# A change to a kernel

A Trainium2 kernel in raw Bass for eight cores. Each change is traced through the code before it is run; then its result is given, and at the end why.

## The inputs

From the reference program:

~~~python
D_MODEL = 1024
BATCH = 1
SEQ = 1024
DEPTH = 1
HEAD_DIM = 64
N_Q_HEADS = 8
N_KV_HEADS = 2
Q_PER_KV = N_Q_HEADS // N_KV_HEADS
ATTN_WIDTH = N_Q_HEADS * HEAD_DIM
KV_WIDTH = N_KV_HEADS * HEAD_DIM
WINDOW = 128
BLOCK = 128
N_BUCKETS = 32
MAX_DISTANCE = 128
CONV_WIDTH = D_MODEL - ATTN_WIDTH
CONV_GROUPS = 8
CONV_K = 3
IN_PROJ_WIDTH = ATTN_WIDTH + 2 * KV_WIDTH + 3 * CONV_WIDTH
D_FF = -(-8 * D_MODEL // (3 * 256)) * 256
N_MOD = 6
EPS = 1e-6
NEG_INF = -1e30
kernel_name = "hymba_swa_sink_shortconv_adaln_block"
_drawn_inputs = setup_inputs
def setup_inputs(seed: int = 0) -> dict:
    key = jax.random.key(seed)
    ks = jax.random.split(key, 20)
    f32 = jnp.float32
    n = lambda k, shape, scale: (jax.random.normal(k, shape, f32) * scale)
    return {
        "x": n(ks[0], (BATCH, SEQ, D_MODEL), 1.0),
        "c": n(ks[1], (BATCH, D_MODEL), 1.0),
        "rel_bias": n(ks[2], (N_BUCKETS, N_Q_HEADS), 0.5),
        "w_ada": n(ks[3], (DEPTH, D_MODEL, N_MOD * D_MODEL), D_MODEL ** -0.5),
        "b_ada": n(ks[4], (DEPTH, N_MOD * D_MODEL), 0.01),
        "g_norm1": 1.0 + n(ks[5], (DEPTH, D_MODEL), 0.02),
        "w_in": n(ks[6], (DEPTH, D_MODEL, IN_PROJ_WIDTH), D_MODEL ** -0.5),
        "sinks": n(ks[7], (DEPTH, N_Q_HEADS), 1.0),
        "conv_w": n(ks[8], (DEPTH, CONV_K, CONV_WIDTH), CONV_K ** -0.5),
        "g_attn_out": 1.0 + n(ks[9], (DEPTH, ATTN_WIDTH), 0.02),
        "g_conv_out": 1.0 + n(ks[10], (DEPTH, CONV_WIDTH), 0.02),
        "w_out": n(ks[11], (DEPTH, D_MODEL, D_MODEL), D_MODEL ** -0.5),
        "g_norm2": 1.0 + n(ks[12], (DEPTH, D_MODEL), 0.02),
        "w_gu": n(ks[13], (DEPTH, D_MODEL, 2 * D_FF), D_MODEL ** -0.5),
        "w_down": n(ks[14], (DEPTH, D_FF, D_MODEL), D_FF ** -0.5),
        "g_final": 1.0 + n(ks[15], (D_MODEL,), 0.02),
    }
def setup_inputs(seed=0):
    import zlib
    import numpy as np
    out = dict(_drawn_inputs(seed))
    spreads = {}
    factors = {'b_ada': 3.245,
     'g_norm1': 3.761,
     'sinks': 29.827,
     'g_attn_out': 69.672,
     'g_conv_out': 68.246,
     'g_norm2': 14.32,
     'g_final': 21.585}
    for name, (base, spread) in spreads.items():
        noise = np.random.default_rng([zlib.crc32(name.encode()), seed]).standard_normal(out[name].shape)
        drawn = base * np.exp(spread * noise) if base else spread * noise
        out[name] = __import__('jax').numpy.asarray(drawn.astype(out[name].dtype))
    for name, factor in factors.items():
        out[name] = (out[name] * factor).astype(out[name].dtype)
    return out
~~~

## The kernel

This version passes the check below. Parts that the changes do not touch are left out, as marked.

~~~python
from contextlib import ExitStack
import concourse.bass as bass
from concourse import mybir
CORES = 8
P = 128
SEQ = 1024
D = 1024
HEAD = 64
HQ = 8
HKV = 2
G = HQ // HKV
ATTN = HQ * HEAD
KVW = HKV * HEAD
CONV = D - ATTN
TAPS = 3
HALO = TAPS - 1
FF = 2816
BUCKETS = 32
WINDOW = 128
MAX_DISTANCE = 128
EPS = 1e-6
MASKED = -1e30
KC = D // P
HALF = 512
CC = CONV // P
AC = ATTN // P
FC = FF // P
FG = FF // (2 * P)
DIAGS = 2 * P
SHIFTS = 8
WINDOW_ROWS = P // 2 + SHIFTS
WINDOWS = DIAGS // SHIFTS - WINDOW_ROWS // SHIFTS + 1
TOK = 2 * P
TC = P + HALO
V_GN1, V_GN2 = 0, KC
V_GATTN = 2 * KC
V_GCONV = V_GATTN + AC
V_TAPS = V_GCONV + CC
V_BIAS = V_TAPS + TAPS * CC
V_SINK = V_BIAS + 6 * KC
V_SHIFT_BIAS, V_SCALE_BIAS, V_GATE_BIAS = V_BIAS, V_BIAS + 2 * KC, V_BIAS + 4 * KC
V_THERE = V_SINK + HQ
V_COLS = V_THERE + 2
SLOTS = 6
SLOT = KC * HALF
GATE_BESIDE = (0, 1)
GATES = [(2, 0), (2, 1), (5, 0), (5, 1)]
PAIRS = KC // 2
MOD_BLOCKS = 4
ORDER = [("mod", 0), ("mod", 1), ("mod", 2), ("kv",), ("q",), ("mod", 3)]
ORDER += [("conv", 0), ("conv", 1), ("conv", 2), ("gate", 0), ("wo", 0), ("wo", 1), ("gate", 1)]
ORDER += [("mod", PAIRS + pair) for pair in range(PAIRS - 1)]
ORDER += [("gu", 0), ("mod", 2 * PAIRS - 1)]
ORDER += [("gu", _g) for _g in range(1, FG)]
for _n in range(6):
    ORDER += [("wd", _n)] + [("gate", 2 + half) for half in range(2) if GATE_BESIDE[half] == _n]
N_CHUNKS = len(ORDER)
AT = {chunk: n for n, chunk in enumerate(ORDER)}
C_KV, C_Q = AT["kv",], AT["q",]
C_GU, C_LAST_MOD = AT["gu", 0], AT["mod", 2 * PAIRS - 1]
GU_AHEAD = 2
C_CONV = [AT["conv", n] for n in range(3)]
C_WO = [AT["wo", half] for half in range(2)]
WD_CHUNKS = [(half, first, (2,) * ((min(KC, FC - first)) // 2)) for half in range(2) for first in range(0, FC, KC)]
WD_CHUNKS[-1] = (*WD_CHUNKS[-1][:2], (2, 1, 1, 1, 1))
PARTS = [1] * N_CHUNKS
# ... lines 67 to 71 left out
PT = 2
PG = KC // PT
PLAIN = 1
PIECES = [(AT["gu", n], q * PARTS[AT["gu", n]] // PG, PT * q, PT) for n in range(FG) for q in range(PG)]
DOWN_FIRST = len(PIECES)
DOWN_PIECES = []
# ... lines 78 to 84 left out
DOWN_HALF = sum(piece[0] == 0 for piece in DOWN_PIECES)
GATE_PIECES = [next(_p for _p in range(DOWN_FIRST, len(PIECES)) if PIECES[_p][0] == AT["wd", _n]) for _n in GATE_BESIDE]
# ... lines 87 to 89 left out
HIGHS, LOWS = 6, 4
F32 = mybir.dt.float32
F32R = mybir.dt.float32r
ALU = mybir.AluOpType
ACT = mybir.ActivationFunctionType
AX = mybir.AxisListType
def hymba_block(nc, xs, cols, rowvecs, bias_tables, w_mod, w_gate, w_kv, w_q,
                w_conv, w_out, w_gu, w_down, out):
    ctx = ExitStack()
    with ctx:
        def sb(name, shape, dt=F32, stack=ctx):
            return stack.enter_context(nc.sbuf_tensor(name, shape, dt))
        def sem(name):
            return ctx.enter_context(nc.semaphore(name))
        ring = sb("ring", [P, SLOTS, SLOT])
        x2 = sb("x2", [P, 2, D])
        condb = sb("condb", [P, D])
        raw = sb("raw", [P, 2 * PAIRS + len(GATES), MOD_BLOCKS])
        gate = sb("gate", [P, 2, KC])
# ... lines 109 to 145 left out
            conv = sb("conv", [P, CC, P], F32, fa)
# ... lines 147 to 159 left out
        def flat(ap):
            return ap.rearrange("p a b -> p (a b)")
# ... lines 162 to 165 left out
        rtab = tables[:, 0:HQ]
        onehot = tables[:, HQ:HQ + DIAGS]
        windows = flat(mT[0:WINDOW_ROWS])[:, 0:WINDOWS * HQ]
        ps = ctx.enter_context(nc.psum_tensor("ps", [P, 8, HALF], F32))
        B_KV, B_Q, B_SCORES, B_CONV = 0, 1, (2, 4), (6, 7)
        B_PROBS, B_ATTN, B_RMS, B_G1, B_WO, B_X1T = (0, 2), 4, (5, 6), (0, 1), (2, 3), 4
        B_GAIN, B_WINDOWS, B_GU, B_HID, B_DOWN, B_G2 = 4, 7, (0, 1), (2, 3), (4, 5), (6, 7)
        B_COND, B_BIAS = 4, 6
        names = """cols_loaded rows_loaded table_loaded x_loaded
            c_loaded cond_spread condb_made
            const_made kz_cleared gain_spread gain_copied windows_made windows_copied bias_spread bias_copied bias_masked
            x_summed rooted mean_made x_scaled x_turned xT_copied
            gate_times gate_summed gate_dotted gate_column gate_spread mod_dotted mod_made gate_made h_made
            kv_done kv_copied q_done q_copied scores_done scores_read max_ready probs_ready den_ready probs_normed
            probs_turned pT_copied pv_done attn_squared attn_summed conv_done group_rooted
            c_copied conv_made conv_squared conv_summed m_attn_made m_conv_made wo_hi wo_lo m_hi m_lo
            out_done x1_made x1_inv x1_squared x1_scaled x1_turned h2_hi h2_lo
            w_hi w_lo piece_done silu_done hid_made hid_turned act_hi act_lo act_copied
            down_done x2_scaled x2_begun x2_made x2_squared x2_gained y_inv y_made y_made_v stored""".split()
        S = {n: sem(n) for n in names}
        loaded = [[sem(f"loaded{b}_{part}") for part in range(5)] for b in range(SLOTS)]
        def slot(n):
            return ring[:, n % SLOTS, :]
        def mod_block(i, b):
            return slot(AT["mod", i])[:, b * D:(b + 1) * D]
        def wait_loaded(engine, n, part=0):
            uses = sum(PARTS[m] > part for m in range(n % SLOTS, n + 1, SLOTS))
            engine.wait_ge(loaded[n % SLOTS][part], 16 * uses)
        block = ctx.enter_context(nc.Block())
        @block.sync
        def _(sp):
            def load(n, src, width, part=0, at=0):
                sp.dma_start(slot(n)[:, at:at + width], src).then_inc(loaded[n % SLOTS][part], 16)
            def block_of(src, at, width, tiles):
                return bass.AP(tensor=src.tensor, offset=src.offset + at * P * width, ap=[[tiles * width, P], [1, tiles * width]])
            def wait_slot(n):
                m = n - SLOTS
                if m == -1:
                    sp.wait_ge(S["windows_made"], 1)
                elif m >= 0 and ORDER[m][0] in ("gu", "wd"):
                    sp.wait_ge(S["w_lo"], sum(piece[0] <= m for piece in PIECES))
                elif m >= 0:
                    kind, *which = ORDER[m]
                    if kind == "kv":
                        sp.wait_ge(S["kv_done"], 1)
                    elif kind == "q":
                        sp.wait_ge(S["q_done"], 1)
                    elif kind == "conv":
                        sp.wait_ge(S["conv_done"], (4 * which[0] + 3) // 3 + 1)
                    elif kind == "wo":
                        sp.wait_ge(S["wo_lo"], PG * (which[0] + 1))
                    elif kind == "mod":
                        sp.wait_ge(S["mod_dotted"], MOD_BLOCKS * (which[0] + 1))
                    elif which[0] < 2:
                        sp.wait_ge(S["gate_summed"], MOD_BLOCKS * (which[0] + 1))
                    else:
                        sp.wait_ge(S["gate_dotted"], MOD_BLOCKS * (which[0] - 1))
            sp.dma_start(x2[:], xs).then_inc(S["x_loaded"], 16)
            for n, (kind, *which) in enumerate(ORDER):
                wait_slot(n)
                if kind == "gate":
                    if which[0] >= 2:
                        continue
                    src = w_gate[which[0]]
                elif kind == "wd":
                    half, first, tiles = WD_CHUNKS[which[0]]
                    at = 0
                    if which[0] in GATE_BESIDE:
                        wait_slot(n + 1)
                    for part, w in enumerate(tiles):
                        if which[0] in GATE_BESIDE:
                            load(n + 1, block_of(w_gate[ORDER[n + 1][1]], part, D, 1), D, part, part * D)
                        load(n, block_of(w_down, half * FC + first + at, HALF, w), w * HALF, part, at * HALF)
                        at += w
# ... lines 240 to 247 left out
                if n == 0:
                    sp.dma_start(col[:], cols).then_inc(S["cols_loaded"], 16)
                if n == C_LAST_MOD:
                    src = w_gu[0]
                    width = src.shape[1] // PARTS[C_GU]
                    for part in range(GU_AHEAD, PARTS[C_GU]):
                        load(C_GU, block_of(src, part, width, 1), width, part, part * width)
            sp.wait_ge(S["y_made_v"], 1)
            sp.dma_start(out[:, HALF:D], x2g[:, HALF:D]).then_inc(S["stored"], 16)
            sp.wait_ge(S["stored"], 32)
        @block.gpsimd
        def _(pool):
            pool.memset(ones[:], 1.0)
            pool.memset(ident[:], 0.0)
            pool.memset(mean4[:, 0:1], 4 * EPS)
            pool.drain()
            pool.affine_select(out=ident[:], in_=ident[:], compare_op=ALU.not_equal, fill=1.0, base=0,
                               pattern=[[-1, P]], channel_multiplier=1).then_inc(S["const_made"], 1)
            pool.memset(kz[:], 0.0).then_inc(S["kz_cleared"], 1)
            def mask_bias():
                pool.wait_ge(S["bias_copied"], 1)
                pool.affine_select(out=bias[:, :, P:TOK], in_=bias[:, :, 0:P], compare_op=ALU.is_gt, fill=MASKED, base=P - 1,
                                   pattern=[[0, HQ], [-1, P]], channel_multiplier=-1)
                pool.drain()
                pool.affine_select(out=bias[:, :, 0:P], in_=bias[:, :, 0:P], compare_op=ALU.is_ge, fill=MASKED, base=1 - P,
                                   pattern=[[0, HQ], [1, P]], channel_multiplier=1).then_inc(S["bias_masked"], 1)
            mask_bias()
            pool.wait_ge(S["condb_made"], 1)
            for j in range(2):
                for b in range(MOD_BLOCKS):
                    chunk = AT["gate", j]
                    wait_loaded(pool, chunk, b)
                    w = slot(chunk)[:, b * D:(b + 1) * D]
                    pool.tensor_tensor(w, w, condb[:], ALU.mult).then_inc(S["gate_times"], 1)
            c_ = X2_PARTS[0]
            pool.wait_ge(S["x2_scaled"], 1)
            pool.tensor_tensor(x2g[:, c_], x2g[:, c_], x1[:, c_], ALU.add).then_inc(S["x2_begun"], 1)
            pool.wait_ge(S["x2_squared"], 1)
            pool.tensor_tensor(x2g[:, c_], x2g[:, c_], row[:, 2, c_], ALU.mult).then_inc(S["x2_gained"], 1)
        @block.scalar
        def _(a):
            def take_root(n, src, width, part):
                a.activation(root[:, n:n + 1], src, ACT.Sqrt, scale=4.0 / width, bias=part).then_inc(S["rooted"], 1)
            a.dma_start(condb[0:1, :], rowvecs[:, D:2 * D]).then_inc(S["c_loaded"], 16)
            a.dma_start(tables, bias_tables).then_inc(S["table_loaded"], 16)
            a.dma_start(row[0:1, 2, :], rowvecs[:, 0:D]).then_inc(S["rows_loaded"], 16)
            a.wait_ge(S["cond_spread"], 1)
            a.activation(condb[:], flat(ps[:, B_COND:B_COND + 2, :]), ACT.Silu).then_inc(S["condb_made"], 1)
            a.wait_ge(S["const_made"], 1)
            a.activation(root[:, 0:1], mean4[:, 0:1], ACT.Sqrt)
            a.wait_ge(S["x_loaded"], 16)
            for t in range(2):
                a.activation(xT[:, 4 * t:4 * t + 4, :].rearrange("p k n -> p (k n)"), x2[:, t, :], ACT.Square,
                             accum_out=sumsq[:, t:t + 1]).then_inc(S["x_summed"], 1)
            a.drain()
            a.wait_ge(S["const_made"], 1)
            for t in range(2):
                take_root(t, sumsq[:, t:t + 1], D, mean4[:, 0:1])
            for t in range(2):
                a.wait_ge(S["x_turned"], t + 1)
                a.activation(xT[:, :, t * P:(t + 1) * P], ps[:, 2 * t:2 * t + 2, :].rearrange("p b (k n) -> p (b k) n", n=P),
                             ACT.Copy).then_inc(S["xT_copied"], 1)
            def make_gate(sub, half, bank):
                a.wait_ge(S["gate_spread"], 2 * sub + half + 1)
                a.activation(row[:, sub, half * HALF:(half + 1) * HALF], ps[:, bank, :], ACT.Copy).then_inc(S["gate_made"], 1)
            a.wait_ge(S["windows_made"], 1)
            a.activation(windows, ps[0:WINDOW_ROWS, B_WINDOWS, 0:WINDOWS * HQ], ACT.Copy).then_inc(S["windows_copied"], 1)
            a.wait_ge(S["gain_spread"], 1)
            a.activation(row[:, 2, :], flat(ps[:, B_GAIN:B_GAIN + 2, :]), ACT.Copy).then_inc(S["gain_copied"], 1)
            a.drain()
            def make_h(pair):
                a.wait_ge(S["mod_made"], pair + 1)
                for k in (2 * pair, 2 * pair + 1):
                    a.activation(hT[:, k, :], xT[:, k, :], ACT.Identity, scale=mod[:, 0, 1, k:k + 1],
                                 bias=mod[:, 0, 0, k:k + 1]).then_inc(S["h_made"], 1)
            make_h(0)
            a.wait_ge(S["bias_spread"], 1)
            a.activation(bias[:, :, 0:P].rearrange("p h (b s) -> p h b s", s=SHIFTS),
                         flat(ps[:, B_BIAS:B_BIAS + 2, :]).rearrange("p (s b h) -> p h b s", s=SHIFTS, h=HQ), ACT.Copy).then_inc(S["bias_copied"], 1)
            for pair in range(1, PAIRS):
                make_h(pair)
            a.wait_ge(S["kz_cleared"], 1)
            a.wait_ge(S["kv_done"], 1)
            for kv in range(HKV):
                r = slice(kv * HEAD, (kv + 1) * HEAD)
                a.activation(kz[r, kv, :], ps[r, B_KV, 0:TOK], ACT.Copy)
            a.activation(vtok[:].rearrange("p t n -> p (t n)"), ps[:, B_KV, TOK:2 * TOK], ACT.Copy).then_inc(S["kv_copied"], 1)
            a.wait_ge(S["q_done"], 1)
            a.activation(qT[:].rearrange("p j n -> p (j n)"), ps[:, B_Q, :], ACT.Copy).then_inc(S["q_copied"], 1)
            def exps(kv):
                a.wait_ge(S["max_ready"], kv + 1)
                for g in range(G):
                    a.activation(s[:, kv, g, :], s[:, kv, g, :], ACT.Exp, bias=negmax[:, kv, g:g + 1],
                                 accum_out=psums[:, kv, g:g + 1])
                a.activation(esink[:, kv, :], sinkarg[:, kv, :], ACT.Exp).then_inc(S["probs_ready"], 1)
            def normalise(kv):
                a.wait_ge(S["den_ready"], kv + 1)
                for g in range(G):
                    ins = a.activation(s[:, kv, g, :], s[:, kv, g, :], ACT.Copy, scale=rden[:, kv, g:g + 1])
                ins.then_inc(S["probs_normed"], 1)
            def copy_c(i):
                a.wait_ge(S["conv_done"], i + 1)
                if i >= 2:
                    a.wait_ge(S["conv_made"], i - 1)
                a.activation(gate_c[:, i % 2, :], ps[:, B_CONV[i % 2], 0:TC], ACT.Copy).then_inc(S["c_copied"], 1)
            def copy_pT(kv):
                a.wait_ge(S["probs_turned"], kv + 1)
                b = B_PROBS[kv]
                a.activation(pT[:, kv].rearrange("p c g q -> p (c g q)"), ps[:, b:b + 2, :].rearrange("p c n -> p (c n)"),
                             ACT.Copy).then_inc(S["pT_copied"], 1)
            def square_conv(i):
                a.wait_ge(S["conv_made"], i + 1)
                a.activation(sq[:, AC + i, :], conv[:, i, :], ACT.Square).then_inc(S["conv_squared"], 1)
            def sum_gate(j, b):
                a.wait_ge(S["gate_times"], MOD_BLOCKS * j + b + 1)
                w = slot(AT["gate", j])[:, b * D:(b + 1) * D]
                a.activation(w, w, ACT.Copy, accum_out=raw[:, 2 * PAIRS + j, b:b + 1]).then_inc(S["gate_summed"], 1)
            def high_wo(p):
                chunk, part = C_WO[p // PG], p % PG
                wait_loaded(a, chunk, part)
                a.activation(flat(wo_hi[:, p]), slot(chunk)[:, part * PT * HALF:(part + 1) * PT * HALF], ACT.Copy).then_inc(S["wo_hi"], 1)
            def high_m(n):
                a.wait_ge(S[("m_attn_made", "m_conv_made")[n]], 1)
                a.activation(flat(m2[:, 0, 4 * n:4 * n + 4, :]), flat(mT[:, 4 * n:4 * n + 4, :]), ACT.Copy).then_inc(S["m_hi"], 1)
            exps(0)
            exps(1)
            a.drain()
            normalise(0)
            normalise(1)
            a.activation(root[:, 4:5], mean4[:, 0:1], ACT.Sqrt)
            copy_c(0)
            copy_c(1)
            square_conv(0)
            copy_pT(0)
            copy_pT(1)
            square_conv(1)
            sum_gate(0, 0)
            sum_gate(0, 1)
            high_wo(0)
            high_wo(1)
            copy_c(2)
            sum_gate(0, 2)
            high_wo(2)
            high_wo(3)
            a.wait_ge(S["pv_done"], 2)
            a.activation(sq[:, 0:AC, :].rearrange("p j n -> p (j n)"), ps[:, B_ATTN, :], ACT.Square).then_inc(S["attn_squared"], 1)
            def root_group(n):
                a.wait_ge(S[("attn_summed", "conv_summed")[n]], 1)
                a.activation(norm[:, n, 0, :], ps[:, B_RMS[n], 0:P], ACT.Sqrt, scale=4.0 / (ATTN, CONV)[n], bias=mean4[:, 0:1]).then_inc(S["group_rooted"], 1)
            square_conv(2)
            root_group(0)
            sum_gate(0, 3)
            high_wo(4)
            copy_c(3)
            high_m(0)
            square_conv(3)
            high_wo(5)
            root_group(1)
            high_wo(6)
            high_wo(7)
            high_m(1)
            for b in range(MOD_BLOCKS):
                sum_gate(1, b)
            make_gate(0, 0, B_G1[0])
            make_gate(0, 1, B_G1[1])
            for half in range(2):
                a.wait_ge(S["x1_made"], half + 1)
                a.activation(ps[:, B_G1[half], :], x1[:, half * HALF:(half + 1) * HALF], ACT.Square,
                             accum_out=sumsq[:, 2 + half:3 + half]).then_inc(S["x1_squared"], 1)
            a.drain()
            a.wait_ge(S["mean_made"], 1)
            take_root(2, sumsq[:, 3:4], D, mean4[:, 1:2])
            a.wait_ge(S["x1_inv"], 1)
            for half in range(2):
                c_ = slice(half * HALF, (half + 1) * HALF)
                a.activation(x1n[:, c_], x1[:, c_], ACT.Copy, scale=inv[:, 2:3]).then_inc(S["x1_scaled"], 1)
            def make_h2(g):
                pair = slice(2 * g, 2 * g + 2)
                a.wait_ge(S["x1_turned"], g // 2 + 1)
                a.wait_ge(S["mod_made"], PAIRS + g + 1)
                for k in (2 * g, 2 * g + 1):
                    a.activation(h2_full[:, k, :], ps[:, B_X1T + k // 4, (k % 4) * P:(k % 4 + 1) * P], ACT.Identity,
                                 scale=mod[:, 1, 1, k:k + 1], bias=mod[:, 1, 0, k:k + 1])
                a.drain()
                a.activation(h2[:, 0, pair, :], h2_full[:, pair, :], ACT.Copy).then_inc(S["h2_hi"], 1)
            def high(p):
                chunk, part, first, tiles = PIECES[p]
                wait_loaded(a, chunk, part)
                if p >= HIGHS:
                    a.wait_ge(S["piece_done"], p - HIGHS + 1)
                a.activation(whi[:, p % HIGHS, 0:tiles, :].rearrange("p k n -> p (k n)"),
                             slot(chunk)[:, first * HALF:(first + tiles) * HALF], ACT.Copy).then_inc(S["w_hi"], 1)
            def silu(n):
                a.wait_ge(S["piece_done"], PG * (n + 1))
                if n >= 2:
                    a.wait_ge(S["hid_turned"], n - 1)
                a.activation(hid[:, n % 2, :], ps[:, B_GU[n % 2], 0:2 * P], ACT.Silu).then_inc(S["silu_done"], 1)
            def act_high(n):
                a.wait_ge(S["hid_turned"], n + 1)
                a.activation(act[:, 0, 2 * n:2 * n + 2, :].rearrange("p k n -> p (k n)"), ps[:, B_HID[n % 2], 0:2 * P], ACT.Copy).then_inc(S["act_hi"], 1)
            make_h2(0)
            make_h2(1)
# ... lines 450 to 469 left out
            a.wait_ge(S["hid_turned"], FG)
            a.activation(act_last[:].rearrange("p k n -> p (k n)"), ps[:, B_HID[(FG - 1) % 2], (2 - PLAIN) * P:2 * P], ACT.Copy).then_inc(S["act_copied"], 1)
            act_high(FG - 1)
            def square_x2(n):
                if n == 0:
                    a.wait_ge(S["x2_begun"], 1)
                else:
                    a.wait_ge(S["x2_made"], n)
                c_ = X2_PARTS[n]
                a.activation(flat(ps[:, B_GU[0]:B_GU[1] + 1, :])[:, c_], x2g[:, c_], ACT.Square,
                             accum_out=sumsq[:, X2_SUMS + n:X2_SUMS + n + 1]).then_inc(S["x2_squared"], 1)
            for p in range(DOWN_FIRST + 4, len(PIECES)):
                high(p)
# ... lines 483 to 494 left out
            a.wait_ge(S["y_inv"], 1)
            a.activation(x2g[:, 0:HALF], x2g[:, 0:HALF], ACT.Copy, scale=inv[:, 3:4]).then_inc(S["y_made"], 1)
            a.wait_ge(S["y_made"], 1)
            a.dma_start(out[:, 0:HALF], x2g[:, 0:HALF]).then_inc(S["stored"], 16)
        @block.vector
        def _(v):
            def inv_sqrt(n, dst, src, width, part, done=None):
                m4, g, w = (nwt[:, i:i + 1] for i in range(3))
                v.tensor_scalar(m4, src, -4.0 / width, part, ALU.mult, ALU.subtract)
                v.wait_ge(S["rooted"], n + 1)
                v.reciprocal(g, root[:, n:n + 1])
                v.drain()
                v.scalar_tensor_tensor(w, g, m4, g, ALU.mult, ALU.mult)
                v.drain()
                ins = v.scalar_tensor_tensor(dst, w, 3.0, g, ALU.add, ALU.mult)
                if done is not None:
                    ins.then_inc(done, 1)
                v.drain()
            v.wait_ge(S["const_made"], 1)
            for t in range(2):
                v.wait_ge(S["x_summed"], t + 1)
                inv_sqrt(t, inv[:, t:t + 1], sumsq[:, t:t + 1], D, mean4[:, 0:1])
                v.tensor_scalar(xn[:, t, :], x2[:, t, :], inv[:, t:t + 1], None, ALU.mult).then_inc(S["x_scaled"], 1)
            def dot(i, b):
                wait_loaded(v, AT["mod", i], b)
                w = mod_block(i, b)
                v.scalar_tensor_tensor(w, w, 1.0, condb[:], ALU.mult, ALU.mult, accum_out=raw[:, i, b:b + 1]).then_inc(S["mod_dotted"], 1)
            def finish_pair(sub, pair):
                i = sub * PAIRS + pair
                v.drain()
                for t in range(2):
                    k = 2 * pair + t
                    b, gain = V_SCALE_BIAS + sub * KC + k, (V_GN1, V_GN2)[sub] + k
                    v.scalar_tensor_tensor(mod[:, sub, 1, k:k + 1], raw[:, i, 2 * t:2 * t + 1], col[:, b:b + 1], col[:, gain:gain + 1], ALU.add, ALU.mult)
                b = V_SHIFT_BIAS + sub * KC + 2 * pair
                v.tensor_tensor(mod[:, sub, 0, 2 * pair:2 * pair + 2], raw[:, i, 1::2], col[:, b:b + 2], ALU.add).then_inc(S["mod_made"], 1)
            def dot_gate(j, b):
                chunk = AT["gate", j]
                wait_loaded(v, chunk, b)
                w = slot(chunk)[:, b * D:(b + 1) * D]
                v.scalar_tensor_tensor(w, w, 1.0, condb[:], ALU.mult, ALU.mult,
                                       accum_out=raw[:, 2 * PAIRS + j, b:b + 1]).then_inc(S["gate_dotted"], 1)
            def finish_gate(j):
                sub, half = divmod(j, 2)
                b = V_GATE_BIAS + sub * KC + 4 * half
                if sub == 0:
                    v.wait_ge(S["gate_summed"], MOD_BLOCKS * (j + 1))
                v.drain()
                v.tensor_tensor(gate[:, sub, 4 * half:4 * half + 4], raw[:, 2 * PAIRS + j, :], col[:, b:b + 4], ALU.add).then_inc(S["gate_column"], 1)
            def make_pair(sub, pair):
                for b in range(MOD_BLOCKS):
                    dot(sub * PAIRS + pair, b)
                finish_pair(sub, pair)
            v.wait_ge(S["condb_made"], 1)
            for b in range(MOD_BLOCKS):
                dot(0, b)
            v.wait_ge(S["cols_loaded"], 16)
            v.tensor_scalar(col[:, V_SCALE_BIAS:V_SCALE_BIAS + 2 * KC], col[:, V_SCALE_BIAS:V_SCALE_BIAS + 2 * KC], 1.0, None, ALU.add)
            finish_pair(0, 0)
            for pair in range(1, PAIRS):
                make_pair(0, pair)
            v.tensor_scalar(nsink[:], col[:, V_SINK:V_SINK + HQ], -1.0, None, ALU.mult)
            v.wait_ge(S["bias_masked"], 1)
            v.tensor_scalar(bias[:, :, P:TOK], bias[:, :, P:TOK], col[:, V_THERE + 1:V_THERE + 2], None, ALU.add)
            v.drain()
            def softmax(kv):
                heads = slice(kv * G, (kv + 1) * G)
                b = B_SCORES[kv]
                v.wait_ge(S["scores_done"], kv + 1)
                v.scalar_tensor_tensor(s[:, kv], ps[:, b:b + 2, :].rearrange("p b (g k) -> p (b g) k", g=2), HEAD ** -0.5,
                                       bias[:, heads, ::-1], ALU.mult, ALU.add).then_inc(S["scores_read"], 1)
                v.drain()
                v.tensor_reduce(top[:, kv, :], s[:, kv], AX.X, ALU.max)
                v.drain()
                v.scalar_tensor_tensor(negmax[:, kv, :], top[:, kv, :], -1.0, nsink[:, heads], ALU.mult, ALU.min)
                v.drain()
                v.tensor_tensor(sinkarg[:, kv, :], negmax[:, kv, :], col[:, V_SINK + kv * G:V_SINK + (kv + 1) * G],
                                ALU.add).then_inc(S["max_ready"], 1)
            def denominators(kv):
                v.wait_ge(S["probs_ready"], kv + 1)
                v.tensor_tensor(rden[:, kv, :], psums[:, kv, :], esink[:, kv, :], ALU.add)
                v.drain()
                v.reciprocal(rden[:, kv, :], rden[:, kv, :]).then_inc(S["den_ready"], 1)
            def gated_conv(i):
                bank, uu, yy = ps[:, B_CONV[i % 2], :], u[:, i % 2, :], y[:]
                v.wait_ge(S["c_copied"], i + 1)
                v.tensor_tensor(uu, bank[:, TC:2 * TC], gate_c[:, i % 2, :], ALU.mult)
                v.drain()
                v.tensor_scalar(uu[:, 0:HALO], uu[:, 0:HALO], col[:, V_THERE:V_THERE + 1], None, ALU.mult)
                v.drain()
                tap = V_TAPS + i
                v.tensor_scalar(yy, uu[:, 0:P], col[:, tap:tap + 1], None, ALU.mult)
                for j in range(1, TAPS):
                    v.drain()
                    v.scalar_tensor_tensor(yy, uu[:, j:j + P], col[:, tap + j * CC:tap + j * CC + 1], yy, ALU.mult, ALU.add)
                v.drain()
                v.tensor_tensor(conv[:, i, :], bank[:, 2 * TC:2 * TC + P], yy, ALU.mult).then_inc(S["conv_made"], 1)
            softmax(0)
            softmax(1)
            denominators(0)
            denominators(1)
            gated_conv(0)
            gated_conv(1)
            def group_norm(n, width):
                root_, m4, g, w = (norm[:, n, i, :] for i in range(4))
                v.wait_ge(S["group_rooted"], n + 1)
                v.tensor_scalar(m4, ps[:, B_RMS[n], 0:P], -4.0 / width, mean4[:, 0:1], ALU.mult, ALU.subtract)
                v.reciprocal(g, root_)
                v.drain()
                v.tensor_tensor(w, g, g, ALU.mult)
                v.drain()
                v.tensor_tensor(w, w, m4, ALU.mult)
                v.drain()
                v.scalar_tensor_tensor(w, w, 3.0, g, ALU.add, ALU.mult)
                v.drain()
                return w
            def merge_attn():
                w = group_norm(0, ATTN)
                for j in range(AC):
                    ins = v.scalar_tensor_tensor(mT[:, j, :], ps[:, B_ATTN, j * P:(j + 1) * P], col[:, V_GATTN + j:V_GATTN + j + 1], w, ALU.mult, ALU.mult)
                ins.then_inc(S["m_attn_made"], 1)
            def merge_conv():
                w = group_norm(1, CONV)
                for i in range(CC):
                    ins = v.scalar_tensor_tensor(mT[:, AC + i, :], conv[:, i, :], col[:, V_GCONV + i:V_GCONV + i + 1], w, ALU.mult, ALU.mult)
                ins.then_inc(S["m_conv_made"], 1)
            def low_wo(p):
                chunk, part = C_WO[p // PG], p % PG
                v.wait_ge(S["wo_hi"], p + 1)
                v.tensor_tensor(wo_lo[p], slot(chunk)[:, part * PT * HALF:(part + 1) * PT * HALF].rearrange("p (k n) -> p k n", n=HALF),
                                wo_hi[:, p], ALU.subtract).then_inc(S["wo_lo"], 1)
            def low_m(n):
                v.wait_ge(S["m_hi"], n + 1)
                k = slice(4 * n, 4 * n + 4)
                v.tensor_tensor(m2[:, 1, k, :], mT[:, k, :], m2[:, 0, k, :], ALU.subtract).then_inc(S["m_lo"], 1)
            low_wo(0)
            low_wo(1)
            gated_conv(2)
            low_wo(2)
            low_wo(3)
            merge_attn()
            finish_gate(0)
            low_wo(4)
            gated_conv(3)
            low_m(0)
            low_wo(5)
            merge_conv()
            low_wo(6)
            low_m(1)
            low_wo(7)
            make_pair(1, 0)
            finish_gate(1)
            for half in range(2):
                c_ = slice(half * HALF, (half + 1) * HALF)
                v.wait_ge(S["gate_made"], half + 1)
                v.wait_ge(S["out_done"], half + 1)
                v.tensor_tensor(x1[:, c_], ps[:, B_WO[half], :], row[:, 0, c_], ALU.mult)
                v.drain()
                v.tensor_tensor(x1[:, c_], x1[:, c_], x2[:, 1, c_], ALU.add).then_inc(S["x1_made"], 1)
                if half == 0:
                    make_pair(1, 1)
            v.wait_ge(S["x1_squared"], 1)
            v.tensor_scalar(mean4[:, 1:2], sumsq[:, 2:3], 4.0 / D, 4 * EPS, ALU.mult, ALU.add).then_inc(S["mean_made"], 1)
            v.drain()
            v.wait_ge(S["x1_squared"], 2)
            inv_sqrt(2, inv[:, 2:3], sumsq[:, 3:4], D, mean4[:, 1:2], S["x1_inv"])
            def low_h2(g):
                v.wait_ge(S["h2_hi"], g + 1)
                k = slice(2 * g, 2 * g + 2)
                v.tensor_tensor(h2[:, 1, k, :], h2_full[:, k, :], h2[:, 0, k, :], ALU.subtract).then_inc(S["h2_lo"], 1)
            def low(p):
                chunk, part, first, tiles = PIECES[p]
                v.wait_ge(S["w_hi"], p + 1)
                if p >= LOWS:
                    v.wait_ge(S["piece_done"], p - LOWS + 1)
                v.tensor_tensor(wlo[:, p % LOWS, 0:tiles, :].rearrange("p k n -> p (k n)"),
                                slot(chunk)[:, first * HALF:(first + tiles) * HALF],
                                whi[:, p % HIGHS, 0:tiles, :].rearrange("p k n -> p (k n)"), ALU.subtract).then_inc(S["w_lo"], 1)
# ... lines 673 to 682 left out
            def hidden(n):
                v.wait_ge(S["silu_done"], n + 1)
                v.tensor_tensor(hid[:, n % 2, :], ps[:, B_GU[n % 2], 2 * P:4 * P], hid[:, n % 2, :], ALU.mult).then_inc(S["hid_made"], 1)
            def act_low(n):
                v.wait_ge(S["act_hi"], n + 1)
                v.tensor_tensor(act[:, 1, 2 * n:2 * n + 2, :].rearrange("p k n -> p (k n)"), ps[:, B_HID[n % 2], 0:2 * P],
                                act[:, 0, 2 * n:2 * n + 2, :].rearrange("p k n -> p (k n)"), ALU.subtract).then_inc(S["act_lo"], 1)
# ... lines 690 to 696 left out
            def low_down(p):
                for half in range(2):
                    b = p - GATE_PIECES[half]
                    if 0 <= b < MOD_BLOCKS:
                        dot_gate(2 + half, b)
                        if b == MOD_BLOCKS - 1:
                            finish_gate(2 + half)
                low(p)
# ... lines 705 to 710 left out
            def scale_x2(n):
                c_ = X2_PARTS[n]
                if n == 0:
                    v.wait_ge(S["piece_done"], DOWN_FIRST + DOWN_HALF)
                else:
                    v.wait_ge(S["down_done"], 1)
                v.wait_ge(S["gate_made"], 3 + (n > 0))
                return v.tensor_tensor(x2g[:, c_], flat(ps[:, B_DOWN[0]:B_DOWN[1] + 1, :])[:, c_], row[:, 1, c_], ALU.mult)
            def add_x1(n):
                c_ = X2_PARTS[n]
                v.tensor_tensor(x2g[:, c_], x2g[:, c_], x1[:, c_], ALU.add).then_inc(S["x2_made"], 1)
# ... lines 722 to 733 left out
            v.wait_ge(S["x2_squared"], 2)
            v.scalar_tensor_tensor(mean4[:, 2:3], sumsq[:, X2_SUMS + 1:X2_SUMS + 2], 4.0 / D, mean4[:, 2:3], ALU.mult, ALU.add).then_inc(S["mean_made"], 1)
            v.drain()
            v.wait_ge(S["x2_squared"], 3)
            inv_sqrt(3, inv[:, 3:4], sumsq[:, X2_SUMS + 2:X2_SUMS + 3], D, mean4[:, 2:3], S["y_inv"])
            v.scalar_tensor_tensor(x2g[:, HALF:D], x2g[:, HALF:D], inv[:, 3:4], row[:, 2, HALF:D], ALU.mult, ALU.mult).then_inc(S["y_made_v"], 1)
        @block.tensor
        def _(pe):
# ... lines 742 to 745 left out
            ins.then_inc(S["cond_spread"], 1)
            def spread_gate(j, bank):
                sub, half = divmod(j, 2)
                pe.wait_ge(S["gate_column"], j + 1)
                for m in range(4):
                    k = 4 * half + m
                    ins = pe.matmul(ps[:, bank, m * P:(m + 1) * P], gate[:, sub, k:k + 1].to_broadcast([P, P]), ident[:], start=True, stop=True)
                ins.then_inc(S["gate_spread"], 1)
            for t in range(2):
                pe.wait_ge(S["x_scaled"], t + 1)
# ... lines 756 to 762 left out
            pe.wait_ge(S["rows_loaded"], 16)
            pe.wait_ge(S["condb_made"], 1)
            for b in range(2):
                ins = pe.matmul(ps[:, B_GAIN + b, :], ones[0:1, :], row[0:1, 2, b * HALF:(b + 1) * HALF], start=True, stop=True)
# ... lines 767 to 779 left out
            def add_kv(k):
                pe.wait_ge(S["h_made"], k + 1)
                ends = dict(stop=k == KC - 1, skip_group_check=True)
                pe.matmul(ps[:, B_KV, 0:TOK], kv[:, 0, k, :], hT[:, k, :], start=k == 0, **ends)
                for t in range(2):
                    ins = pe.matmul(ps[:, B_KV, TOK + t * KVW:TOK + (t + 1) * KVW], hT[:, k, t * P:(t + 1) * P], kv[:, 1, k, :], start=False, **ends)
                return ins
            def add_q(k):
                for j in range(AC):
                    ins = pe.matmul(ps[:, B_Q, j * P:(j + 1) * P], wq[:, j, k, :], hT[:, k, P:TOK], start=k == 0 and j == 0, stop=k == KC - 1, skip_group_check=True)
                return ins
# ... lines 791 to 798 left out
            add_q(KC - 1).then_inc(S["q_done"], 1)
            def conv_tile(i, first=0, last=3):
                if i >= 2 and first == 0:
                    pe.wait_ge(S["conv_made"], i - 1)
                for m in range(first, last):
                    tile = 3 * i + m
                    chunk = C_CONV[tile // 4]
                    wait_loaded(pe, chunk)
                    w = slot(chunk).rearrange("p (t k n) -> p t k n", t=4, k=KC)
                    width = P if m == 2 else TC
                    for k in range(KC):
                        ins = pe.matmul(ps[:, B_CONV[i % 2], m * TC:m * TC + width], w[:, tile % 4, k, :], hT[:, k, TOK - width:TOK],
                                        start=k == 0, stop=k == KC - 1)
                if last == 3:
                    ins.then_inc(S["conv_done"], 1)
            def turn_probs(kv_):
                pe.wait_ge(S["probs_normed"], kv_ + 1)
                for c_ in range(2):
                    for g in range(G):
                        ins = pe.transpose(ps[:, B_PROBS[kv_] + c_, g * P:(g + 1) * P], s[:, kv_, g, c_ * P:(c_ + 1) * P], ident[:])
                ins.then_inc(S["probs_turned"], 1)
            def pv(kv_):
                pe.wait_ge(S["pT_copied"], kv_ + 1)
                for c_ in range(2):
                    ins = pe.matmul(ps[kv_ * HEAD:(kv_ + 1) * HEAD, B_ATTN, :], vtok[:, c_, kv_ * HEAD:(kv_ + 1) * HEAD],
                                    pT[:, kv_, c_].rearrange("p g q -> p (g q)"), start=c_ == 0, stop=c_ == 1)
                ins.then_inc(S["pv_done"], 1)
            pe.wait_ge(S["kv_copied"], 1)
            pe.wait_ge(S["q_copied"], 1)
            pe.wait_ge(S["gain_copied"], 1)
            pe.wait_ge(S["bias_copied"], 1)
            for kv_ in range(HKV):
                for g in range(G):
                    ins = pe.matmul(ps[:, B_SCORES[kv_] + g // 2, (g % 2) * TOK:(g % 2 + 1) * TOK], qT[:, g, :], kz[:, kv_, :], start=True, stop=True)
                ins.then_inc(S["scores_done"], 1)
            conv_tile(0)
            conv_tile(1)
            turn_probs(0)
            pe.wait_ge(S["scores_read"], 2)
            turn_probs(1)
            conv_tile(2)
            pv(0)
            pv(1)
            conv_tile(3, 0, 1)
            pe.wait_ge(S["attn_squared"], 1)
            for j in range(AC):
                ins = pe.matmul(ps[:, B_RMS[0], 0:P], ones[:], sq[:, j, :], start=j == 0, stop=j == AC - 1)
            ins.then_inc(S["attn_summed"], 1)
            conv_tile(3, 1, 3)
            pe.wait_ge(S["conv_squared"], CC)
            for i in range(CC):
                ins = pe.matmul(ps[:, B_RMS[1], 0:P], ones[:], sq[:, AC + i, :], start=i == 0, stop=i == CC - 1)
            ins.then_inc(S["conv_summed"], 1)
            def project(half, n):
                for p in range(half * PG + 2 * n, half * PG + 2 * n + 2):
                    pe.wait_ge(S["wo_hi"], p + 1)
                    for q in range(PT):
                        k = PT * (p % PG) + q
                        for m in range(2):
                            if m == 1 and q == 0:
                                pe.wait_ge(S["m_lo"], n + 1)
                            pe.matmul(ps[:, B_WO[half], :], m2[:, m, k, :], wo_hi[:, p, q, :], start=k == 0 and m == 0, stop=False)
# ... lines 861 to 879 left out
            def high_products(p, bank, lhs, first_tile, tiles, start):
                pe.wait_ge(S["w_hi"], p + 1)
                for q in range(tiles):
                    for m in range(2):
                        pe.matmul(ps[:, bank, :], lhs[:, m, first_tile + q, :], whi[:, p % HIGHS, q, :], start=start and q == 0 and m == 0, stop=False)
            def low_products(p, bank, lhs, first_tile, tiles, stop):
                pe.wait_ge(S["w_lo"], p + 1)
                for q in range(tiles):
                    ins = pe.matmul(ps[:, bank, :], lhs[:, 0, first_tile + q, :], wlo[:, p % LOWS, q, :], start=False, stop=stop and q == tiles - 1)
                ins.then_inc(S["piece_done"], 1)
            def turn_hidden(n):
                pe.wait_ge(S["hid_made"], n + 1)
                if n >= 2:
                    pe.wait_ge(S["act_lo"], n - 1)
                for q in range(2):
                    ins = pe.transpose(ps[:, B_HID[n % 2], q * P:(q + 1) * P], hid[:, n % 2, q * P:(q + 1) * P], ident[:])
                ins.then_inc(S["hid_turned"], 1)
# ... lines 897 to 908 left out
            def low_down(n):
                half, first, tiles = DOWN_PIECES[n]
                low_products(DOWN_FIRST + n, B_DOWN[half], act, first, tiles, half == 0 and first + tiles == FC)
# ... lines 912 to 922 left out
            def plain_down(q):
                wait_loaded(pe, N_CHUNKS - 1, PARTS[N_CHUNKS - 1] - PLAIN + q)
                at = (FC - PLAIN - WD_CHUNKS[-1][1] + q) * HALF
                return pe.matmul(ps[:, B_DOWN[1], :], act_last[:, q, :], slot(N_CHUNKS - 1)[:, at:at + HALF], start=False, stop=q == PLAIN - 1)
# ... lines 927 to 929 left out
def bucket_diagonals():
    import math
    import numpy as np
    table = np.zeros((BUCKETS, DIAGS), np.float32)
    exact = BUCKETS // 2
    for i in range(DIAGS):
        dist = (i + 1) % WINDOW
        b = dist if dist < exact else min(
            exact + int(math.log(dist / exact) / math.log(MAX_DISTANCE / exact) * (BUCKETS - exact)), BUCKETS - 1)
        table[b, i] = 1.0
    return table
def kernel(x, c, rel_bias, w_ada, b_ada, g_norm1, w_in, sinks, conv_w, g_attn_out, g_conv_out, w_out,
# ... lines 942 to 945 left out
    def tiles(w):
        return w.reshape(-1, P, w.shape[1]).transpose(1, 0, 2)
    def vec(a):
        return a.reshape(-1, P).T
    x, w_ada, b_ada, w_in = x[0], w_ada[0], b_ada[0], w_in[0]
    blocks = np.concatenate([np.zeros((P, D), x.dtype), x]).reshape(CORES + 1, P, D)
    paired = np.arange(ATTN).reshape(HKV, G, HEAD).transpose(1, 0, 2).reshape(-1)
    def in_parts(a, *chunk):
        return a.reshape(P, PARTS[AT[chunk]], -1).transpose(1, 0, 2).reshape(P, -1)
    def mod_pair(sub, pair):
        return np.concatenate([w_ada[:, v * D + k * P:v * D + (k + 1) * P].T for k in (2 * pair, 2 * pair + 1) for v in (3 * sub + 1, 3 * sub)], axis=1)
    mods = np.stack([in_parts(mod_pair(sub, pair), "mod", PAIRS * sub + pair) for sub in range(2) for pair in range(PAIRS)])
    gates = np.stack([in_parts(np.concatenate([w_ada[:, v * D + k * P:v * D + (k + 1) * P].T for k in range(4 * h, 4 * h + 4)], axis=1), "gate", j)
                      for j, (v, h) in enumerate(GATES)])
    def column_tiles(w):
        return w.reshape(KC, P, -1, P).transpose(1, 2, 0, 3).reshape(P, -1)
# ... lines 962 to 993 left out
    for core in range(CORES):
        there = core > 0
        own = {
            "xs": np.ascontiguousarray(blocks[core:core + 2].transpose(1, 0, 2)),
            "cols": np.concatenate([cols, np.tile(np.array([[float(there), 0.0 if there else MASKED]], np.float32), (P, 1))], axis=1),
# ... lines 999 to 1003 left out
    args = [nc.dram_tensor(name, maps[0][name].shape, F32, kind="ExternalInput").ap() for name in order]
    out = nc.dram_tensor("out", (P, D), F32, kind="ExternalOutput").ap()
# ... lines 1006 to 1009 left out
~~~

## The check

Each version is built for the chip and then run in the instruction-level simulator with its race detector on. The run must end, and the outputs must be finite and agree with the reference within bounds. A version can fail by a data race, a semaphore race, a deadlock, NaN or inf, wrong values, a read of memory that it has not written, or a refusal by the build. The simulator fills memory that was never written with NaN and refuses most reads of bytes that still belong to an earlier tile.

## Change 1, to the kernel above

~~~diff
--- before.py
+++ after.py
@@ -48,7 +48,7 @@
 PAIRS = KC // 2
 MOD_BLOCKS = 4
 ORDER = [("mod", 0), ("mod", 1), ("mod", 2), ("kv",), ("q",), ("mod", 3)]
-ORDER += [("conv", 0), ("conv", 1), ("conv", 2), ("gate", 0), ("wo", 0), ("wo", 1), ("gate", 1)]
+ORDER += [("conv", 0), ("gate", 0), ("conv", 1), ("gate", 1), ("conv", 2), ("wo", 0), ("wo", 1)]
 ORDER += [("mod", PAIRS + pair) for pair in range(PAIRS - 1)]
 ORDER += [("gu", 0), ("mod", 2 * PAIRS - 1)]
 ORDER += [("gu", _g) for _g in range(1, FG)]
@@ -175,7 +175,7 @@
             c_loaded cond_spread condb_made
             const_made kz_cleared gain_spread gain_copied windows_made windows_copied bias_spread bias_copied bias_masked
             x_summed rooted mean_made x_scaled x_turned xT_copied
-            gate_times gate_summed gate_dotted gate_column gate_spread mod_dotted mod_made gate_made h_made
+            gate_dotted gate_column gate_spread mod_dotted mod_made gate_made h_made
             kv_done kv_copied q_done q_copied scores_done scores_read max_ready probs_ready den_ready probs_normed
             probs_turned pT_copied pv_done attn_squared attn_summed conv_done group_rooted
             c_copied conv_made conv_squared conv_summed m_attn_made m_conv_made wo_hi wo_lo m_hi m_lo
@@ -216,10 +216,8 @@
                         sp.wait_ge(S["wo_lo"], PG * (which[0] + 1))
                     elif kind == "mod":
                         sp.wait_ge(S["mod_dotted"], MOD_BLOCKS * (which[0] + 1))
-                    elif which[0] < 2:
-                        sp.wait_ge(S["gate_summed"], MOD_BLOCKS * (which[0] + 1))
                     else:
-                        sp.wait_ge(S["gate_dotted"], MOD_BLOCKS * (which[0] - 1))
+                        sp.wait_ge(S["gate_dotted"], MOD_BLOCKS * (which[0] + 1))
             sp.dma_start(x2[:], xs).then_inc(S["x_loaded"], 16)
             for n, (kind, *which) in enumerate(ORDER):
                 wait_slot(n)
@@ -272,13 +270,6 @@
                 pool.affine_select(out=bias[:, :, 0:P], in_=bias[:, :, 0:P], compare_op=ALU.is_ge, fill=MASKED, base=1 - P,
                                    pattern=[[0, HQ], [1, P]], channel_multiplier=1).then_inc(S["bias_masked"], 1)
             mask_bias()
-            pool.wait_ge(S["condb_made"], 1)
-            for j in range(2):
-                for b in range(MOD_BLOCKS):
-                    chunk = AT["gate", j]
-                    wait_loaded(pool, chunk, b)
-                    w = slot(chunk)[:, b * D:(b + 1) * D]
-                    pool.tensor_tensor(w, w, condb[:], ALU.mult).then_inc(S["gate_times"], 1)
             c_ = X2_PARTS[0]
             pool.wait_ge(S["x2_scaled"], 1)
             pool.tensor_tensor(x2g[:, c_], x2g[:, c_], x1[:, c_], ALU.add).then_inc(S["x2_begun"], 1)
@@ -358,10 +349,6 @@
             def square_conv(i):
                 a.wait_ge(S["conv_made"], i + 1)
                 a.activation(sq[:, AC + i, :], conv[:, i, :], ACT.Square).then_inc(S["conv_squared"], 1)
-            def sum_gate(j, b):
-                a.wait_ge(S["gate_times"], MOD_BLOCKS * j + b + 1)
-                w = slot(AT["gate", j])[:, b * D:(b + 1) * D]
-                a.activation(w, w, ACT.Copy, accum_out=raw[:, 2 * PAIRS + j, b:b + 1]).then_inc(S["gate_summed"], 1)
             def high_wo(p):
                 chunk, part = C_WO[p // PG], p % PG
                 wait_loaded(a, chunk, part)
@@ -381,33 +368,27 @@
             copy_pT(0)
             copy_pT(1)
             square_conv(1)
-            sum_gate(0, 0)
-            sum_gate(0, 1)
-            high_wo(0)
-            high_wo(1)
-            copy_c(2)
-            sum_gate(0, 2)
-            high_wo(2)
-            high_wo(3)
             a.wait_ge(S["pv_done"], 2)
             a.activation(sq[:, 0:AC, :].rearrange("p j n -> p (j n)"), ps[:, B_ATTN, :], ACT.Square).then_inc(S["attn_squared"], 1)
+            copy_c(2)
             def root_group(n):
                 a.wait_ge(S[("attn_summed", "conv_summed")[n]], 1)
                 a.activation(norm[:, n, 0, :], ps[:, B_RMS[n], 0:P], ACT.Sqrt, scale=4.0 / (ATTN, CONV)[n], bias=mean4[:, 0:1]).then_inc(S["group_rooted"], 1)
             square_conv(2)
+            high_wo(0)
             root_group(0)
-            sum_gate(0, 3)
-            high_wo(4)
+            high_wo(1)
+            high_wo(2)
             copy_c(3)
             high_m(0)
             square_conv(3)
+            high_wo(3)
+            root_group(1)
+            high_wo(4)
             high_wo(5)
-            root_group(1)
             high_wo(6)
+            high_m(1)
             high_wo(7)
-            high_m(1)
-            for b in range(MOD_BLOCKS):
-                sum_gate(1, b)
             make_gate(0, 0, B_G1[0])
             make_gate(0, 1, B_G1[1])
             for half in range(2):
@@ -537,8 +518,6 @@
             def finish_gate(j):
                 sub, half = divmod(j, 2)
                 b = V_GATE_BIAS + sub * KC + 4 * half
-                if sub == 0:
-                    v.wait_ge(S["gate_summed"], MOD_BLOCKS * (j + 1))
                 v.drain()
                 v.tensor_tensor(gate[:, sub, 4 * half:4 * half + 4], raw[:, 2 * PAIRS + j, :], col[:, b:b + 4], ALU.add).then_inc(S["gate_column"], 1)
             def make_pair(sub, pair):
@@ -592,9 +571,17 @@
             softmax(0)
             softmax(1)
             denominators(0)
+            dot_gate(0, 0)
+            dot_gate(0, 1)
             denominators(1)
+            dot_gate(0, 2)
+            dot_gate(0, 3)
+            finish_gate(0)
             gated_conv(0)
             gated_conv(1)
+            for b in range(MOD_BLOCKS):
+                dot_gate(1, b)
+            finish_gate(1)
             def group_norm(n, width):
                 root_, m4, g, w = (norm[:, n, i, :] for i in range(4))
                 v.wait_ge(S["group_rooted"], n + 1)
@@ -627,23 +614,21 @@
                 v.wait_ge(S["m_hi"], n + 1)
                 k = slice(4 * n, 4 * n + 4)
                 v.tensor_tensor(m2[:, 1, k, :], mT[:, k, :], m2[:, 0, k, :], ALU.subtract).then_inc(S["m_lo"], 1)
+            gated_conv(2)
             low_wo(0)
+            merge_attn()
             low_wo(1)
-            gated_conv(2)
+            gated_conv(3)
+            low_m(0)
             low_wo(2)
             low_wo(3)
-            merge_attn()
-            finish_gate(0)
+            merge_conv()
             low_wo(4)
-            gated_conv(3)
-            low_m(0)
             low_wo(5)
-            merge_conv()
+            low_m(1)
             low_wo(6)
-            low_m(1)
             low_wo(7)
             make_pair(1, 0)
-            finish_gate(1)
             for half in range(2):
                 c_ = slice(half * HALF, (half + 1) * HALF)
                 v.wait_ge(S["gate_made"], half + 1)
@@ -836,15 +821,17 @@
             turn_probs(0)
             pe.wait_ge(S["scores_read"], 2)
             turn_probs(1)
-            conv_tile(2)
+            conv_tile(2, 0, 2)
             pv(0)
             pv(1)
+            conv_tile(2, 2, 3)
             conv_tile(3, 0, 1)
             pe.wait_ge(S["attn_squared"], 1)
             for j in range(AC):
                 ins = pe.matmul(ps[:, B_RMS[0], 0:P], ones[:], sq[:, j, :], start=j == 0, stop=j == AC - 1)
             ins.then_inc(S["attn_summed"], 1)
             conv_tile(3, 1, 3)
+            spread_gate(0, B_G1[0])
             pe.wait_ge(S["conv_squared"], CC)
             for i in range(CC):
                 ins = pe.matmul(ps[:, B_RMS[1], 0:P], ones[:], sq[:, AC + i, :], start=i == 0, stop=i == CC - 1)
~~~

### Trace

1. The diff, hunk by hunk.
- ORDER: gate 0 and gate 1 move between the conv chunks, which changes slots.
- Names: `gate_times` and `gate_summed` go.
- `wait_slot`: every gate waits on `gate_dotted`, 4·(j+1).
- Pool: the multiplies for gates 0 and 1 and the `condb_made` wait go.
- Scalar: `sum_gate` goes, and `high_wo`, `copy_c`, `high_m` are reordered.
- Vector: `finish_gate` loses a wait, `dot_gate(0..1, b)` is added and `finish_gate` moves up beside softmax, and `gated_conv`, `low_wo`, merges are reordered.
- Tensor: `conv_tile(2)` is split around `pv`, and `spread_gate(0, B_G1[0])` is added after `conv_tile(3, 1, 3)`, touching PSUM bank 0 and `gate_spread`.

2. Ring slots. The new indices are conv0 6, gate0 7, conv1 8, gate1 9, conv2 10, wo0 11, wo1 12, mod4..6 13..15, gu0 16, mod7 17. With `m = n - SLOTS`: 7 waits `mod_dotted` 8, 9 waits `kv_done`, 10 waits `q_done`, 11 waits `mod_dotted` 16, 12 waits `conv_done` 2, 13 waits `gate_dotted` 4, 14 waits `conv_done` (4+3)//3+1 = 3, 15 waits `gate_dotted` 8, 16 waits `conv_done` 4, 17 waits `wo_lo` 4, 18 waits `wo_lo` 8. Conv chunk 1 holds tiles 4..7, and the third conv ends with tile 8, so 3 covers it. Every overwrite follows its last reader.

3. Gate counts later. Gates 0 and 1 add 8 to `gate_dotted`; gate 2 then waits 12. `dot_gate(2, b)` takes the count from 8 to 12. The new formula fits. Lines 240 to 247 are left out and cannot be checked for old names.

4. Does `dot_gate` early have legal inputs? `wait_loaded(v, chunk, b)` covers the slot; `condb` was awaited through `condb_made` at the start of the mod dots. Both SBUF inputs start at partition 0. `raw[:, 8 + j, b]` is written there, and `finish_gate` has `v.drain()` before reading it. `col` was awaited with `cols_loaded`. Dropping the `gate_summed` wait is sound, since Vector itself now writes `raw`.

5. Could the new order hang? Vector: `gated_conv(0)` follows `finish_gate(0)`; gate0's load needs only `mod_dotted` 8, long past. `dot_gate(1, b)` needs chunk 9, which needs `kv_done`. Tensor: `conv_tile(2, 0, 2)` waits `conv_made` 1, then `pv` waits `pT_copied`, which Scalar issues before `square_conv(1)`. Scalar then waits `pv_done` 2, then `conv_done` 3, given by `conv_tile(2, 2, 3)`. No wait in this chain points back.

6. The tail of the same chain. Tensor `conv_tile(3, 0, 1)` waits `conv_made` 2, then `attn_squared`, given. Scalar: `square_conv(2)` needs `gated_conv(2)`, which needs `c_copied` 3; `high_wo(0)` needs wo0; `root_group(0)` needs `attn_summed`. Vector: `low_wo(0)`, `merge_attn`, `low_wo(1)`, `gated_conv(3)` with `c_copied` 4, which Scalar gives after `high_wo(2)`. `merge_conv` needs `group_rooted` 2, after `conv_squared` 4. `low_m(0)` and `low_m(1)` follow their `m_hi`. The order is acyclic.

7. Split conv: with `first == 2` no `conv_made` wait runs, but the same bank 6 was opened by `conv_tile(2, 0, 2)` on the same queue. `conv_done` rises only at `last == 3`. The matmuls of each tile stay together, so no accumulation group is broken.

8. Does the early spread overwrite live bytes in bank 0? Banks 0 and 1 held the turned probabilities of kv 0, read by `copy_pT(0)`; `pv(0)` waits `pT_copied` 1 earlier on Tensor. That first write is safe. It waits `gate_column` 1, given by Vector before `gated_conv(0)`.

9. Where was this spread done before? `make_gate(sub, half, bank)` waits `gate_spread` 2·sub + half + 1, so `make_gate(0, 0)` needs 1 and `make_gate(0, 1)` needs 2. Only `spread_gate` visibly increments it, once per call, and the printed old Tensor code has no call. An old call for gate 0 cannot precede `q_done`: it waits `gate_column` 1, which Vector then gave after `merge_attn`, itself dependent on `q_done`. Between there and the `conv_summed` lines everything is printed. So the old calls for gates 0 and 1 lie in the left-out Tensor lines after `project` begins, and the diff deletes none there.

10. Counting with the addition: the new call gives `gate_spread` 1. The retained gate 0 call gives 2 and writes bank 0 again. The gate 1 call gives 3. Scalar's `make_gate(0, 0, B_G1[0])` is released at 1 and reads `ps[:, 0, :]`, while the second gate 0 spread writes that bank. `make_gate(0, 1, B_G1[1])` is released at 2, the second completion for gate 0, and reads bank 1 while the gate 1 spread may be unwritten or in progress.

11. Does anything order those pairs? Scalar's wait is satisfied one increment too soon, so it does not order the read of bank 1 after the gate 1 matmuls. Holding them until the read would need a Tensor wait on `gate_made` or later; the left-out lines cannot be checked for one. Were one there, bank 1 would still hold transposed probabilities, giving wrong values. The Trainium skill's PSUM page requires a semaphore guard per bank × quadrant between a TensorE write and a ScalarE read, even for different bytes, because the hardware does not arbitrate. The guard here counts the wrong call.

12. Is it a semaphore race instead? All increments of `gate_spread` come from Tensor matmuls, and the same skill states that MATMULs complete in program order. The counts are deterministic but shifted, so the failure lies in the data accesses.

13. Ranking: the shifted `gate_spread` count is the sole fault found, and is met on every schedule at bank 0 or bank 1. Slots, waits and accumulators close. The unseen lines leave the placement of the old calls as an inference from counts. The forecast is an unordered Tensor write against a Scalar read in PSUM, with wrong values as the second possibility.

Verdict before the run: it fails with a data race (chance of passing: 12 in 100).

### Result

The version failed with a data race.

~~~text
PsumBankConflict: PSUM bank conflict (core 0): PE WRITE(ps) and the earlier Activation READ(ps) both use PSUM bank 0, partitions 0-31, and nothing orders them: the earlier instruction is Activation instruction #69 and engine PE is only synchronized with Activation instructions through #65.
Prior Instruction I-333 : ACT Activation wait:S[gate_spread]>=1 out=[dt.float32@row_set:[[3072, 128], [1, 512]]] in=[dt.float32@ps_set:[[4096, 128], [1, 512]], 0, 1, 0] func=ActivationFunctionType.Copy  update:S[gate_made]++1
Current Instruction I-1561 :  PE Matmult wait:S[gate_column]>=1 out=[dt.float32@ps_set:[[4096, 128], [1, 128]]] in=[dt.float32@ident_set:[[128, 128], [1, 128]], dt.float32@gate_set:[[16, 128], [0, 128]]] start_tensor_calc=True stop_tensor_calc=True tile_size=(128, 128) tile_position=(0, 0) 
~~~

## Trying a fix

Steps 9 to 11 found it: I-1561, the PE matmul waiting `gate_column>=1`, is the second gate 0 spread into bank 0; I-333, Activation #69, read there on `gate_spread>=1`. One spread per gate must remain, and only the added call is printed, so it goes.

~~~diff
--- before.py
+++ after.py
@@ -832,5 +832,4 @@
             ins.then_inc(S["attn_summed"], 1)
             conv_tile(3, 1, 3)
-            spread_gate(0, B_G1[0])
             pe.wait_ge(S["conv_squared"], CC)
             for i in range(CC):
~~~

With one call per gate, `gate_spread` reaches 1 and 2 when banks 0 and 1 hold their gates, as `make_gate` counts. The earlier dots only make `gate_column` ready sooner, and Tensor has already waited on `pT_copied` before the retained spreads. Slot waits, `gate_dotted` totals and the reordered engines close without a cycle. The left-out `PARTS` and buffer placement lines remain the risk, with a second fault hidden behind the first. Chance of passing: 88 in 100.

The patched version passed the check.

The patched version passed, so in the simulator the kernel needs no second gate 0 spread; it was not run on a chip. The patch cures the fault. It gives up the early spread of gate 0 on Tensor, and keeps the change's other parts. Deleting the later call would keep it, but that call stands in left-out lines; the forecast's "before the retained spreads" rests on those lines too.

## Why change 1 failed

In an ordered sequence of increments, a count short of the total identifies the same event as long as the increments up to it stay the same. `make_gate` relies on that through `2 * sub + half + 1`: before the change, one `spread_gate` call per gate made counts 1 and 2 mean that gates 0 and 1 were spread, so each read followed its own spread. The wait on `gate_column` here orders the second gate 0 spread after Vector's column, not after Scalar's read.

A chip can be harmed too: the Trainium skill's PSUM page says that a TensorE write and a ScalarE read of one bank and quadrant at once raise `PSUM_COLLISION` and corrupt the read. The shifted count also lets the bank 1 copy start after gate 0's second spread, before gate 1's (not run).

The trace in hindsight. The forecast was right, and by the real cause: steps 9 and 10 counted a second gate 0 spread, and step 11 found no order between it and the read.

Step 9 rested on left-out lines for the retained calls; the message, and the pass of the patched version without the added call, support a later gate 0 call. Step 3 left lines 240 to 247 open; the patched version settles that for the simulator. Step 11's question of a Tensor wait in left-out lines is settled for bank 0 by "only synchronized with Activation instructions through #65". The bank 1 pair stays not run. Step 2's slot counts recount correctly.

To carry over. When a call that increments a counting semaphore is added earlier or moved, check that its old call is gone: a duplicate releases each later wait on that count one call early.
